# State-space and gated-recurrence layers with feed-forwards in seven-product block matmuls

A Trainium2 kernel in Tile, and a series of changes to it. Each change is traced through the code, then its result is given.

The feed-forward `ffn` computes its matrix products by a seven-product block scheme: `Left` loads and sums weight blocks in `r` tiles, splits them into float32r high and low parts, and `Unit` accumulates the three-term `mm3` products in PSUM. `Steps` first records all matmul steps and callbacks to run before them (a callback may register more), and `Steps.run` then emits them in order under `manual_schedule` for PE, DVE, Activation and SP. In later pairs product 3 is itself computed by seven smaller products over an even and an odd column tile together (`Inner`). `Hidden` stores the gated results and their sums to DRAM, and `down` loads them back for the last matrix. Tile supplies the semaphores and gives each tag a fixed number of slots (8 for `r`, 9 for `t`, 8 for `s`), released after a tile's last access.

## The inputs

The reference program's inputs, by name, type and shape:

~~~text
x_prompt: float32 [1, 1024, 1024]
x_sample: float32 [8, 1, 1024]
state_hgrn: float32 [1, 8, 4, 128, 128]
state_ssm: float32 [1, 8, 8, 64, 128]
state_conv: float32 [1, 8, 3, 1024]
meta_tokens: float32 [16, 1024]
lb_logits: float32 [2, 512]
norm_ffn1: float32 [1, 1024]
w_ffn1_gate: float32 [1, 1024, 2816]
w_ffn1_up: float32 [1, 1024, 2816]
w_ffn1_down: float32 [1, 2816, 1024]
norm_mix: float32 [1, 1024]
w_in: float32 [1, 1024, 3592]
hg_norm: float32 [1, 512]
conv_w: float32 [1, 4, 1024]
conv_b: float32 [1, 1024]
dt_bias: float32 [1, 8]
a_log: float32 [1, 8]
d_skip: float32 [1, 8]
ssm_norm: float32 [1, 512]
w_out: float32 [1, 1024, 1024]
norm_ffn2: float32 [1, 1024]
w_ffn2_gate: float32 [1, 1024, 2816]
w_ffn2_up: float32 [1, 1024, 2816]
w_ffn2_down: float32 [1, 2816, 1024]
norm_final: float32 [1024]
~~~

## The kernel

This version passes the check below. Parts that the changes do not touch are left out, as marked.

~~~python
import math
from contextlib import ExitStack
import concourse.bass as bass
import concourse.tile as tile
from concourse import mybir
from concourse.masks import make_identity
from concourse._compat import with_exitstack
F32 = mybir.dt.float32
F32R = mybir.dt.float32r
U8 = mybir.dt.uint8
AF = mybir.ActivationFunctionType
ALU = mybir.AluOpType
PSUM = bass.MemoryType.PSUM
DRAM = bass.MemoryType.DRAM
P = 128
D = 1024
KT = D // P
NM = 16
SEQ = 1024
TP = NM + SEQ
NS = 8
T = TP + NS
DFF = 2816
EPS = 1e-6
Q = T // 4
CHUNKS = [(0, 350), (350, 350), (700, 348)]
TO = T - NM
CHUNKS_O = [(NM, 344), (NM + 344, 344), (NM + 688, 344)]
CW = 350
SW = 1056
NH = 4
SLOTS = {"u": 30, "s": 8}
NC = 9
CT = [(128 * c, 128) for c in range(8)] + [(1024, 16)]
LEVELS = [1, 2, 4, 8, 16, 32, 64]
C_Q, C_F, C_I, C_G, C_Z, C_X, C_DT = 0, 512, 1024, 1536, 2048, 2560, 3584
class Pack:
    def __init__(self, K, tag="s"):
        self.K = K
        self.tag = tag
        self.left = 0
    def tile(self, shape, dt=F32):
        n = 1
        for s in shape[1:]:
            n *= s
        if n > self.left:
            self.cur = self.K.slot(self.tag)
            self.left = SW
        t = self.cur[: shape[0], SW - self.left : SW - self.left + n]
        self.left -= n
        if len(shape) == 3:
            t = t.rearrange("p (a b) -> p a b", a=shape[1])
        elif len(shape) == 4:
            t = t.rearrange("p (a b c) -> p a b c", a=shape[1], b=shape[2])
        return t
class Core:
    def __init__(self, ctx, tc):
        self.nc = tc.nc
        self.tc = tc
        ent = ctx.enter_context
        self.const = ent(tc.tile_pool(name="const", bufs=1))
        self.wsp = ent(tc.tile_pool(name="wsp", bufs=6))
        self.tmp = ent(tc.tile_pool(name="tmp", bufs=2))
        self.sml = ent(tc.tile_pool(name="sml", bufs=2))
        self.mis = ent(tc.tile_pool(name="mis", bufs=4, space=PSUM))
        self.dram = ent(tc.tile_pool(name="dr", bufs=1, space=DRAM))
        self.big = ent(tc.tile_pool(name="big", bufs=1))
        self.n = 0
        self.junk = None
        self.tokens(T)
        self.banks_ = ent(ExitStack())
        self.banks(1)
    def tokens(self, n):
        self.T, self.Q = n, n // 4
    def banks(self, n):
        self.banks_.close()
        self.acc = self.banks_.enter_context(self.tc.tile_pool(name="acc", bufs=4 // n, space=PSUM))
        self.pairs = n == 2
# ... lines 79 to 86 left out
    def uid(self, s):
        self.n += 1
        return f"{s}_{self.n}"
    def slot(self, tag, w=SW, dt=F32):
        t = self.big.tile([P, SW], dt, tag=tag, name=self.uid(tag), bufs=SLOTS[tag])
        return t[:, :w]
    def t(self, w=CW):
        t = self.tmp.tile([P, 2 * Q], F32, tag="t", name=self.uid("t"), bufs=9)
        return t[:, :w]
    def raw(self, w=512):
        t = self.tmp.tile([P, 512], F32, tag="r", name=self.uid("r"), bufs=8)
        return t[:, :w]
    def psum2(self):
        assert self.pairs
        return self.acc.tile([P, 2, 512], F32, tag="acc", name=self.uid("acc"))
    def psum(self):
        assert not self.pairs
        return self.acc.tile([P, 512], F32, tag="acc", name=self.uid("acc"))
    def psm(self):
        return self.mis.tile([P, 512], F32, tag="mis", name=self.uid("mis"))
    def pack(self, tag="s"):
        return Pack(self, tag)
    def ws(self, dt=F32R):
        return self.wsp.tile([P, 1024], dt, tag="ws", name=self.uid("ws"))
# ... lines 111 to 123 left out
    def split(self, src, hi, lo):
        self.nc.scalar.copy(hi, src)
        self.nc.vector.tensor_sub(lo, src, hi.bitcast(F32))
    def mm3(self, ps, whi, wlo, xhi, xlo, first, last, more=False):
        mm = self.nc.tensor.matmul
        mm(ps, whi, xhi, start=first, stop=False, skip_group_check=more)
        mm(ps, whi, xlo, start=False, stop=False, skip_group_check=more)
        mm(ps, wlo, xhi, start=False, stop=last, skip_group_check=more)
# ... lines 132 to 161 left out
class Norm:
    def __init__(self, K, h, spread=None):
        self.K, self.h, self.spread = K, h, spread
        self.rt = {}
        self.sq = {}
        self.newton = {}
# ... lines 168 to 171 left out
    def add(self, k, q):
        K = self.K
        hs = self.h[k][:, q * self.K.Q : q * self.K.Q + self.K.Q]
        if q not in self.sq:
            self.sq[q] = K.t(self.K.Q)
            self.an = K.nc.scalar.activation(self.sq[q], hs, AF.Square)
        else:
            t = K.t(self.K.Q)
            self.an = K.nc.scalar.activation(t, hs, AF.Square)
            K.nc.gpsimd.tensor_add(self.sq[q], self.sq[q], t)
    def begin(self, q, table=True):
        K = self.K
        if not self.spread and q // 2 not in self.rt:
            self.rt[q // 2] = K.t(2 * self.K.Q)
        ps = K.psm()
        K.nc.tensor.matmul(ps[:, :self.K.Q], K.ones[D], self.sq[q], start=True, stop=True)
        self.newton[q] = K.rstd(self.r(q), ps[:, :self.K.Q], self.K.Q, self.an if table else None)
# ... lines 189 to 191 left out
    def finish(self, q):
        self.newton[q]()
    def begin_half(self, half):
        K = self.K
# ... lines 196 to 202 left out
        def newton():
# ... lines 204 to 207 left out
            out = self.spread.tile()[:, half * 2 * self.K.Q : half * 2 * self.K.Q + 2 * self.K.Q]
            nc.vector.scalar_tensor_tensor(out, l, 3.0 * 2.0 ** (-2.0 / 3.0), r, ALU.add, ALU.mult)
        self.newton[half, half] = newton
class Spread:
    def __init__(self, K):
        self.K = K
        self.t = None
    def tile(self):
        if self.t is None:
            self.t = self.K.slot("u", self.K.T)
        return self.t
    def quarter(self, q):
        return self.tile()[:, q * self.K.Q : q * self.K.Q + self.K.Q]
    def lanes(self, n, cs):
        return self.tile().rearrange("p (c n t) -> p n c t", c=2, n=2)[:, n, cs]
def new_x(K):
    K.xhi, K.xlo = ([K.slot("u", T, F32R) for k in range(KT)] for i in range(2))
# ... lines 225 to 235 left out
ORDER = (1, 6, 2, 5, 7, 3, 4)
class Blocks:
    def __init__(self, K, half):
        self.K, self.half = K, half
        self.b, self.op = {}, {}
    def new(self, p):
        self.b[p] = self.K.slot("u", self.K.T)
        return self.b[p]
    def scaled(self, h, wcol, ps):
        for p in ps:
# ... lines 246 to 248 left out
            for k in range(4):
                self.K.nc.scalar.activation(t[:, k * self.K.Q : k * self.K.Q + self.K.Q], h[k0 + k][:, q * self.K.Q : q * self.K.Q + self.K.Q], AF.Identity, scale=wcol[:, k0 + k : k0 + k + 1])
    def sum_(self, p):
        x, y = {5: (7, 1), 6: (3, 5), 7: (3, 7), 4: (2, 6)}[p]
        x, y = self.b[x], self.b[y]
        t = self.b[p] if p == 7 else self.new(p)
        self.K.nc.vector.tensor_sub(t, x, y)
    def cast(self, p):
        hi = self.K.slot("u", self.K.T, F32R)
        self.op[p] = hi, None
        self.K.nc.scalar.copy(hi, self.b[p])
    def low(self, p):
        hi = self.op[p][0]
        lo = self.K.slot("u", self.K.T, F32R)
        self.op[p] = hi, lo
        self.K.nc.vector.tensor_sub(lo, self.b[p], hi.bitcast(F32))
def proj(K, wh, wl, evac, chunks=CHUNKS):
    for c0, w in chunks:
        ps = K.psum()[:, :w]
# ... lines 268 to 274 left out
class Fill:
    def __init__(self, K, units):
        self.K = K
        self.units = units
        self.done = set()
        self.jobs, self.period, self.n = [], 1, 0
        self.steps = self.run()
    def run(self):
        K = self.K
        def load(i):
            return [K.weights(w) for w in self.units[i][1]] if i < len(self.units) else None
        ahead = load(0)
        for i, (name, _, begin, seq) in enumerate(self.units):
            weights = ahead
            evs = begin()
            ahead = load(i + 1)
            for u, (c0, w) in seq:
                wh, wl = weights[u]
                ps = K.psum()[:, :w]
                for k in range(KT):
                    K.mm3(ps, wh[k], wl[k], K.xhi[k][:, c0 : c0 + w], K.xlo[k][:, c0 : c0 + w], k == 0, k == KT - 1)
                    if k == KT - 1:
                        evs[u](c0, w, ps)
                    yield
            self.done.add(name)
# ... lines 300 to 308 left out
class Steps:
    def __init__(self):
        self.steps = []
        self.at = {}
    def before(self, i, fn):
        self.at.setdefault(max(i, 0), []).append(fn)
    def add(self, mm, post=None):
        self.steps.append((mm, post))
    def run(self):
        for i, (mm, post) in enumerate(self.steps):
            for fn in self.at.pop(i, ()):
                fn()
            mm()
            if post:
                post()
        for i in sorted(self.at):
            for fn in self.at[i]:
                fn()
class Left:
    def __init__(self, K, srcs, n):
        self.K, self.n = K, n
        self.srcs = dict(zip((1, 7, 4, 2), srcs))
        self.raw, self.w = {}, {}
    def load(self, p):
        self.raw[p] = self.K.raw(self.n * P)
        self.K.nc.sync.dma_start(self.raw[p].rearrange("p (k c) -> p k c", k=self.n), self.srcs[p])
    def sum_(self, p):
        x, y, op = {5: (7, 4, ALU.add), 6: (5, 1, ALU.subtract), 7: (1, 7, ALU.subtract), 3: (2, 6, ALU.subtract)}[p]
        if p not in self.raw:
            self.raw[p] = self.K.raw(self.n * P)
        self.K.nc.vector.tensor_tensor(self.raw[p], self.raw[x], self.raw[y], op)
    def hi(self, p):
        self.w[p] = self.K.ws()
        self.K.nc.scalar.copy(self.w[p][:, : self.n * P], self.raw[p])
    def lo(self, p):
        w, t = self.n * P, self.w[p]
        self.K.nc.vector.tensor_sub(t[:, 512 : 512 + w], self.raw[p], t[:, :w].bitcast(F32))
    def split(self, p):
        self.hi(p)
        self.lo(p)
    def plan(self, S, s0, late, sums, order=ORDER, at=range(0, 14, 2)):
        his = [i - 4 + late for i in at]
        for ps, ds, fn in (
            ((1, 7, 4, 2), (-10, -10, -9, -9) if sums == 2 else (-11, -11, -10, -10), self.load),
            ((5, 6, 7, 3), [d + sums for d in (-7, -7, -6, -4 if sums == 2 else -5)], self.sum_),
            (order, his, self.hi),
            (order, [d + 1 for d in his], self.lo),
        ):
            for p, d in zip(ps, ds):
                S.before(s0 + d, lambda p=p, fn=fn: fn(p))
def product(K, ps, w, op, n, first, last, more=False):
    for k in range(n):
        ks = slice(k * K.Q, k * K.Q + K.Q)
        wh, wl = (w[:, o + k * P : o + k * P + P] for o in (0, 512))
        K.mm3(ps, wh, wl, op[0][:, ks], op[1][:, ks], first and k == 0, last and k == n - 1, more)
class Unit:
    def __init__(self, K, w, ops, n, post):
        self.K, self.w, self.ops, self.n, self.post = K, w, ops, n, post
        self.ps = {}
    def bank(self, p, cs, mis):
        b = {2: 1, 3: 5, 4: 7}.get(p, p)
        if (b, cs) not in self.ps:
            K = self.K
            if len(cs) == 2:
                self.ps[b, cs] = K.psum2()[:, :, :self.K.Q]
            else:
                self.ps[b, cs] = (K.psm() if mis and b == 7 else K.psum())[:, None, :self.K.Q]
        return self.ps[b, cs]
    def step(self, S, p, c, cs, mis=False):
        def mm():
            new = p in (1, 6, 5, 7)
            b = self.bank(p, cs, mis)
            product(self.K, b[:, cs.index(c)], self.w[p], self.ops[c][p], self.n, new, True, not new)
        S.add(mm, (lambda: self.post(p, slice(cs[0], cs[-1] + 1), self.bank(p, cs, mis))) if c == cs[-1] else None)
    def both(self, S):
        for p in ORDER:
            for c in range(2):
                self.step(S, p, c, (0, 1))
def halves(t):
    return t.rearrange("p (c t) -> p c t", c=2)
ORDER6 = (1, 6, 2, 5, 7, 4)
class Inner:
    def __init__(self, K, ops, op=None):
        self.K, self.ops = K, ops
        self.op = {} if op is None else op
        self.raw, self.w, self.ps = {}, {}, {}
        self.then, self.out = {}, {}
    def next(self):
        return Inner(self.K, self.ops, self.op)
    def half(self, c, h):
        n = 2 * self.K.Q
        return tuple(x[:, h * n : h * n + n] for x in self.ops[c].op[3])
    def operands(self):
        K, nc = self.K, self.K.nc
        n = 2 * K.Q
        t = K.slot("u", K.T)
        a, b, d = t[:, :n], t[:, n : 2 * n], K.slot("s", K.T)[:, :n]
        self.op.update({1: self.half(0, 0), 2: self.half(0, 1), 3: self.half(1, 1), 4: self.half(1, 0)})
        def whole(t, c, h):
            hi, lo = self.half(c, h)
            nc.vector.tensor_add(t, hi.bitcast(F32), lo.bitcast(F32))
        def cast(p, src):
            if p not in self.op:
                o = K.slot("s", K.T, F32R)
                self.op[p] = o[:, :n], o[:, n : 2 * n]
            nc.scalar.copy(self.op[p][0], src)
        def low(p, src):
            nc.vector.tensor_sub(self.op[p][1], src, self.op[p][0].bitcast(F32))
        sub = nc.vector.tensor_sub
        return [
            lambda: whole(a, 1, 0), lambda: whole(b, 0, 0), lambda: sub(b, a, b), lambda: cast(5, b), lambda: low(5, b),
            lambda: whole(d, 1, 1), lambda: sub(b, d, b), lambda: cast(6, b), lambda: low(6, b),
            lambda: sub(a, d, a), lambda: cast(7, a), lambda: low(7, a),
            lambda: whole(d, 0, 1), lambda: sub(b, d, b),
        ], [lambda: cast(4, b), lambda: low(4, b)]
    def begin(self, S, s0):
        K, nc = self.K, self.K.nc
        f, g = self.raw.pop(0), self.raw.pop(1)
        tmp = K.slot("u", K.T)
        s = tmp[:, :512]
        self.z, self.v = (tmp[:, 512 + i * K.Q : 512 + i * K.Q + K.Q] for i in range(2))
        def sums():
            nc.vector.tensor_add(s[:, :256], g[:, :256], g[:, 256:])
            nc.vector.tensor_sub(s[:, 256:], s[:, :256], f[:, :256])
        def sum7():
            nc.vector.tensor_sub(g[:, :256], f[:, :256], g[:, :256])
        def sum3():
            nc.vector.tensor_sub(f[:, 256:], f[:, 256:], s[:, 256:])
        def hi(i, src):
            self.w[i] = K.ws()
            nc.scalar.copy(self.w[i][:, : src.shape[1]], src)
        def lo(i, src):
            w = src.shape[1]
            nc.vector.tensor_sub(self.w[i][:, 512 : 512 + w], src, self.w[i][:, :w].bitcast(F32))
        for at, fn, *args in (
            (2, sums), (3, sum7), (5, hi, 0, f), (6, lo, 0, f), (6, sum3), (6, hi, 1, s), (7, lo, 1, s),
            (7, hi, 2, g), (8, lo, 2, g), (9, hi, 3, f[:, 256:]), (10, lo, 3, f[:, 256:]),
        ):
            S.before(s0 + at, lambda fn=fn, args=args: fn(*args))
    def step(self, S, *ps):
        def mm():
            for p in ps:
                self.product(p)
                self.post(p)
        S.add(mm)
    def product(self, p):
        K = self.K
        b = {2: 1, 3: 5, 4: 7}.get(p, p)
        new = b == p
        if new:
            self.ps[b] = K.psm()[:, : K.Q]
        i, o = {1: (0, 0), 2: (0, 256), 5: (1, 0), 6: (1, 256), 7: (2, 0), 4: (2, 256), 3: (3, 0)}[p]
        w, (hi, lo) = self.w[i], self.op[p]
        for k in range(2):
            wh, wl = (w[:, x + k * P : x + k * P + P] for x in (o, 512 + o))
            ks = slice(k * K.Q, k * K.Q + K.Q)
            K.mm3(self.ps[b], wh, wl, hi[:, ks], lo[:, ks], new and k == 0, k == 1, not new)
    def post(self, p):
        nc = self.K.nc
        add = nc.vector.tensor_add
        z, v, x, y = self.z, self.v, self.out[0](), self.out[1]()
        ps = self.ps[{2: 1, 3: 5, 4: 7}.get(p, p)]
        if p == 1:
            nc.scalar.copy(z, ps)
        elif p == 6:
            add(v, ps, z)
            add(y, y, v[:, None, :].broadcast_to([P, 2, self.K.Q]))
            add(x[:, 1], x[:, 1], v)
        elif p == 5:
            add(y[:, 1], ps, y[:, 1])
        else:
            t = {7: y[:, 1], 2: x[:, 0], 3: x[:, 1], 4: y[:, 0]}[p]
            add(t, ps, t)
def pair(K, S, wg, wu, f, ops, spread, hid, late_r, first=None, inner=None):
    nc = K.nc
    fs = slice(f * P, f * P + P)
    s0 = len(S.steps)
    wait = late_r > 14
    tm = {}
    left = Left(K, [wg[:, 0:4, fs], wu[:, 0:4, fs], wu[:, 4:8, fs], wg[:, 4:8, fs]], 4)
    def temp(n, cs):
        if n not in tm:
            tm[n] = halves(K.t(2 * K.Q))
        return tm[n][:, cs]
    def times_r(n, i, cs, src=None):
        t = temp(n, cs)
        nc.vector.tensor_mul(t, t if src is None else src, spread.lanes(i, cs))
        return t
    def post(p, cs, b):
        if p == 1:
            nc.scalar.copy(temp("z", cs), b)
        elif p == 6:
            nc.vector.tensor_add(temp("v", cs), b, temp("z", cs))
        elif p == 2 and (f == 0 or wait and f == 1):
            nc.scalar.copy(temp("g0", cs), b)
        elif p == 2:
            t = times_r("g0", 0, cs, b)
            nc.scalar.activation(t, t, AF.Silu)
        elif p == 5:
            nc.vector.tensor_add(temp("x", cs), b, temp("v", cs))
        elif p == 7:
            nc.vector.tensor_add(temp("u1", cs), b, temp("x", cs))
            if inner:
                times_r("u1", 1, cs)
        elif p == 3:
            nc.vector.tensor_add(temp("g1", cs), b, temp("v", cs))
            if f == 0:
                return
            if wait and f == 1:
                silu(0, cs)
            silu(1, cs)
            times_r("u1", 1, cs)
        elif inner:
            t = temp("v", cs)
            nc.vector.tensor_add(t, b, t)
            tm["u0"] = tm["v"]
            times_r("u0", 0, cs)
            product_(0, cs)
        else:
            nc.vector.tensor_add(temp("u0", cs), b, temp("v", cs))
            if f == 0:
                return
            times_r("u0", 0, cs)
            for n in range(2):
                product_(n, cs)
    def silu(n, cs):
        t = times_r(f"g{n}", n, cs)
        nc.scalar.activation(t, t, AF.Silu)
    def product_(n, cs):
        if "h" not in tm:
            tm["h"] = True
            hid.append(K.slot("s", K.T))
        nc.vector.tensor_mul(halves(hid[0][:, n * 2 * K.Q : n * 2 * K.Q + 2 * K.Q])[:, cs], temp(f"g{n}", cs), temp(f"u{n}", cs))
    if inner:
        i = f % 2
        left.plan(S, s0, 0, 2 * i, ORDER6, ((0, 2, 4, 6, 8, 12), (0, 4, 6, 8, 10, 14))[i])
        unit = Unit(K, left.w, [o.op for o in ops], 4, post)
        def both(*ps):
            for p in ps:
                for c in range(2):
                    unit.step(S, p, c, (0, 1))
        def keep():
            inner.raw[i] = left.raw[3]
        cs = slice(0, 2)
        def gate():
            tm["g1"] = tm["x"]
            silu(1, cs)
        S.before(s0, keep)
        inner.then[i] = (gate, lambda: product_(1, cs))
        inner.out[i] = lambda: temp("x", cs)
        if i == 0:
            both(1, 6, 2, 5, 7)
            inner.last = lambda: both(4)
            return
        S.before(s0 + 3, lambda: inner.begin(S, s0 + 2))
        both(1)
        inner.last()
        both(6, 2, 5, 7)
        inner.step(S, 1, 6)
        inner.step(S, 5, 7)
        both(4)
        inner.step(S, 2, 3)
        inner.step(S, 4)
        e = len(S.steps)
        for at, fn in ((0, inner.then[0][0]), (2, inner.then[1][0]), (3, inner.then[0][1]), (5, inner.then[1][1])):
            S.before(e + at, fn)
        return
    if not first:
        left.plan(S, s0, int(f == 1), 3 * int(f == 1))
        Unit(K, left.w, [o.op for o in ops], 4, post).both(S)
        return
    late = {}
    def post_first(p, cs, b):
        if p == 5:
            late[p] = b
        else:
            post(p, cs, b)
            if p == 6:
                post(5, cs, late[5])
    order = first(S, left)
    unit = Unit(K, left.w, [o.op for o in ops], 4, post_first)
    for ps_ in (order[:6], order[6:]):
        for c in range(2):
            for p in ps_:
                unit.step(S, p, c, (c,), True)
    cs = slice(0, 2)
    for i, (fn, *args) in enumerate(((silu, 0, cs), (silu, 1, cs), (times_r, "u0", 0, cs), (product_, 0, cs), (times_r, "u1", 1, cs), (product_, 1, cs))):
        S.before(s0 + late_r + i, lambda fn=fn, args=args: fn(*args))
FP = DFF // P // 2
DORDER = (1, 5, 6, 7, 3, 4, 2)
GROUPS = [(0, 4), (4, 4), (8, 3)]
class Hidden:
    def __init__(self, K):
        self.K = K
        self.d = {p: K.dram.tile([P, 2, FP, self.K.Q], F32, name=K.uid("hd")) for p in ORDER}
    def jobs(self, S, i, hid, e0, e1, inner):
        K = self.K
        t, b = {}, {}
        def block(n):
            return hid[n // 2][0][:, n % 2 * 2 * self.K.Q : n % 2 * 2 * self.K.Q + 2 * self.K.Q]
        def val(p):
            return b[p] if p in b else block({1: 0, 12: 1, 2: 2, 3: 3}[p])
        def sub(p, x, y):
            s = {5: 0, 6: 0, 7: 1, 4: 1}[p]
            if s not in t:
                t[s] = K.slot("s", self.K.T)
            o = (p in (6, 4)) * 2 * self.K.Q
            b[p] = t[s][:, o : o + 2 * self.K.Q]
            K.nc.vector.tensor_sub(b[p], val(x), val(y))
        def store(p):
            K.nc.sync.dma_start(self.d[p][:, :, i, :], halves(val(p)))
        ats = (e0 + 1, e1 + 1, e1 + 3, e1 + 5) if not inner else (e1 + 4, e1 + 6, e1 + 8, e1 + 10) if i < FP - 1 else (e1 + 4, e1 + 6, e1 + 7, e1 + 8)
        for at, args in zip(ats, ((5, 12, 1), (6, 3, 5), (7, 3, 12), (4, 2, 6))):
            S.before(at, lambda args=args: sub(*args))
            S.before(at + 2, lambda p=args[0]: store(p))
        for at, p in ((e0 + (6 if inner else 2), 1), (e1 + (7 if inner else 1), 3), (e1 + 2, 2)):
            S.before(at, lambda p=p: store(p))
    def load(self, S, p, at):
        K = self.K
        op = [{}, {}]
        def load(g, c):
            i, n = GROUPS[g]
            op[c][g] = K.slot("u", n * self.K.Q, F32R), K.slot("u", n * self.K.Q, F32R)
            K.nc.sync.dma_start(op[c][g][1].bitcast(F32), self.d[p][:, c, i : i + n].rearrange("p n t -> p (n t)"))
        def hi(g, c):
            hi, lo = op[c][g]
            K.nc.scalar.copy(hi, lo.bitcast(F32))
        def lo(g, c):
            hi, lo = op[c][g]
            K.nc.vector.tensor_sub(lo, lo.bitcast(F32), hi.bitcast(F32))
        for (g, c), l, s in zip([(g, c) for g in range(3) for c in range(2)], *at):
            S.before(l, lambda g=g, c=c: load(g, c))
            S.before(s, lambda g=g, c=c: hi(g, c))
            S.before(s + 1, lambda g=g, c=c: lo(g, c))
        return op
def down(K, S, wdv, hidden, src, h, after):
    nc = K.nc
    s0 = len(S.steps)
    hs = []
    sums, w = {}, {}
    def tiles(j):
        for _ in range(2):
            h.append(K.slot("s", K.T))
            hs.append(h[-1].rearrange("p (c n t) -> p c n t", c=2, n=2))
    def residual(o, at):
        box = []
        def load():
            box.append(K.slot("u", K.T))
            nc.sync.dma_start(box[0], src(o))
        S.before(at - 8, load)
        S.before(at, lambda: nc.vector.tensor_add(h[o], h[o], box[0]))
    for o in range(KT):
        residual(o, s0 + 74 + 5 * o)
    def pieces(p, j, g, b, tag, late=0):
        i0, n = GROUPS[g]
        raw = {}
        def load(a):
            i, o = {11: (0, 0), 12: (1, 0), 21: (0, 1), 22: (1, 1)}[a]
            raw[a] = K.raw(n * P)
            nc.sync.dma_start(raw[a].rearrange("p (k c) -> p k c", k=n), wdv[:, 2 * i0 + i : 2 * (i0 + n) : 2, (2 * j + o) * P : (2 * j + o) * P + P])
        def val(x):
            return raw[x] if x in raw else sums[j, g]
        def sum_(x, y, op):
            if p == 5:
                if (j % 2, g) == (0, 0):
# ... lines 674 to 676 left out
        def hi():
            src = val({1: 11, 7: 22, 4: 22, 2: 12}.get(p, 0))
            w[p, j, g] = K.ws() if tag is None else K.slot(tag, 1024, F32R)
            nc.scalar.copy(w[p, j, g][:, : n * P], src)
            box.append(src)
        def lo():
            t = w[p, j, g]
            nc.vector.tensor_sub(t[:, 512 : 512 + n * P], box[0], t[:, : n * P].bitcast(F32))
# ... lines 685 to 692 left out
    def matmuls(p, j, g, c, op, ps):
        product(K, ps, w[p, j, g], op[c][g], GROUPS[g][1], g == 0, g == 2)
    def post(p, j, cs, b):
        if p == 1:
            tiles(j)
            for i in range(2):
                for n in range(2):
                    nc.scalar.mul(hs[2 * j + i][:, cs, n], b, 0.5)
            return
        for i, n in {5: ((0, 1), (1, 1)), 6: ((0, 1), (1, 0), (1, 1)), 7: ((1, 0), (1, 1)), 3: ((0, 1),), 4: ((1, 0),), 2: ((0, 0),)}[p]:
            t = hs[2 * j + i][:, cs, n]
            nc.vector.scalar_tensor_tensor(t, b, 0.5, t, ALU.mult, ALU.add)
        for i, n in {3: ((0, 1), (1, 1)), 4: ((1, 0),), 2: ((0, 0),)}.get(p, ()):
            if then:
                for c in range(cs.start, cs.stop):
                    then(2 * j + i, 2 * c + n)
    for a, p in enumerate(DORDER):
# ... lines 710 to 715 left out
        if a < 6:
            for j in range(KT // 2):
                box = []
                for g in range(3):
                    pieces(p, j, g, b + 6 * j + 2 * g, None)
                    for c in range(2):
                        def mm(p=p, j=j, g=g, c=c, op=op, box=box):
                            if not box:
                                box.append(K.psum2()[:, :, :K.Q])
                            matmuls(p, j, g, c, op, box[0][:, c])
                        S.add(mm, (lambda p=p, j=j, box=box: post(p, j, slice(0, 2), box[0])) if (g, c) == (2, 1) else None)
        else:
            S.before(b, lambda: K.banks(1))
            then = after(S, h, b - 48 + 24, b + 12, b + 24)
            for j in range(KT // 2):
                for g in range(3):
                    pieces(p, j, g, b + 3 * j + g, None if j < 2 else "u", (0, 0, 1, 2, 3, 4)[3 * j + g] if j < 2 else 0)
            for c in range(2):
                for j in range(KT // 2):
                    box = []
                    for g in range(3):
                        def mm(p=p, j=j, g=g, c=c, op=op, box=box):
                            if not box:
                                box.append(K.psum()[:, :K.Q])
                            matmuls(p, j, g, c, op, box[0])
                        S.add(mm, (lambda p=p, j=j, c=c, box=box: post(p, j, slice(c, c + 1), box[0][:, None])) if g == 2 else None)
def ffn(K, wg, wu, wd, ops, spread, src, first, after, late_r):
    NF = DFF // P
    wgv = wg.rearrange("(k p) c -> p k c", p=P)
    wuv = wu.rearrange("(k p) c -> p k c", p=P)
    wdv = wd.rearrange("(f p) c -> p f c", p=P)
    E = mybir.EngineType
    with K.tc.manual_schedule(engines={E.PE, E.DVE, E.Activation, E.SP}):
        S = Steps()
        S.before(14, lambda: K.banks(2))
        hidden = Hidden(K)
        inner = Inner(K, ops)
        for i in range(NF // 2):
            hid, e = [], []
            rec = inner.next() if i >= 3 else None
            if i == 1:
                def operands(s0=len(S.steps) + 8):
                    made, late = inner.operands()
                    for n, fn in enumerate(made):
                        S.before(s0 + 3 * n, fn)
                    for n, fn in enumerate(late):
                        S.before(s0 + 56 + 3 * n, fn)
                S.before(len(S.steps) + 7, operands)
            for f in (2 * i, 2 * i + 1):
                hid.append([])
                pair(K, S, wgv, wuv, f, ops, spread, hid[-1], late_r, first if f == 0 else None, rec)
                e.append(len(S.steps))
            hidden.jobs(S, i, hid, *([late_r + 6, max(late_r + 7, e[1])] if i == 0 else e), rec)
        h = []
        down(K, S, wdv, hidden, src, h, after)
        S.run()
    return h
def constants(K, a):
    nc = K.nc
    cst = K.const
    K.ident = cst.tile([P, P], F32, name="ident")
    make_identity(nc, K.ident)
    K.ones = {}
    for n in (1, D):
        K.ones[n] = cst.tile([P, P], F32, name=f"ones{n}")
        nc.vector.memset(K.ones[n], 1.0 / n)
    K.eps = cst.tile([P, 1], F32, name="eps")
    nc.vector.memset(K.eps, EPS)
    K.lna = cst.tile([P, 1], F32, name="lna")
    nc.vector.memset(K.lna, -math.log(2.0) / 3.0)
def parameters(K, a):
# ... lines 787 to 796 left out
    first = K.const.tile([P, 8], F32, name="col1")
    K.col = K.const.tile([P, n - 8], F32, name="col")
# ... lines 799 to 806 left out
def constants_mix(K, a):
# ... lines 808 to 810 left out
    K.tri = cst.tile([P, P], F32, name="tri")
    nc.gpsimd.affine_select(K.tri, K.ones[1], pattern=[[1, P]], compare_op=ALU.is_ge, fill=0.0, base=0, channel_multiplier=-1)
    K.mid = cst.tile([P, 32], U8, name="mid")
# ... lines 814 to 816 left out
    for m in LEVELS[:5]:
        nb = 64 // m
        f = K.sml.tile([P, 64], F32, tag="mf", name=K.uid("mf"))
# ... lines 820 to 823 left out
        u = cst.tile([P, 16], U8, name=f"mask{m}")
# ... lines 825 to 828 left out
    e = K.st0.tile([P, 12])
# ... lines 830 to 835 left out
    K.lb = cst.tile([P, 4], F32, name="lb")
    K.oml = cst.tile([P, 4], F32, name="oml")
    nc.vector.tensor_mul(K.lb, e[:, 0:4], e[:, 8:12])
    nc.vector.tensor_scalar(K.oml, K.lb, -1.0, 1.0, ALU.mult, ALU.add)
    K.dtb = K.st.tile([P, 8])
    nc.sync.dma_start(K.dtb, a["dt_bias"].to_broadcast([P, 8]))
    K.an = K.st.tile([P, 8])
# ... lines 843 to 845 left out
    K.dcol = K.st.tile([P, 4])
    for hf in range(2):
        nc.sync.dma_start(K.dcol[64 * hf : 64 * hf + 64, :], a["d_skip"].rearrange("l (j f) -> f l j", f=2)[hf].to_broadcast([64, 4]))
    K.sel16 = cst.tile([16, 8], F32, name="sel16")
    s2 = K.sml.tile([16, 8], F32, tag="s2", name="s2", bufs=1)
# ... lines 851 to 857 left out
class Input:
    def __init__(self, K, a, wcol, ops, spread):
        self.K, self.wcol, self.ops, self.spread = K, wcol, ops, spread
        self.a = a
        self.raw = {}
        self.x = {}
        self.tiles = [(2 * Q * c + t0, min(P, 2 * Q - t0)) for c in range(2) for t0 in range(0, 2 * Q, P)]
        self.st = K.sml.tile([P, 3, 10], F32, tag="st0", name="st0", bufs=1)
        K.nc.vector.memset(self.st, 1.0)
        self.d = K.dram.tile([D, T], F32, name="xT")
    def load(self, *tiles):
        a = self.a
        parts = [(0, NM, a["meta_tokens"]), (NM, TP, a["x_prompt"][0]), (TP, T, a["x_sample"].rearrange("b s d -> (b s) d"))]
        for i in tiles:
            t0, n = self.tiles[i]
            self.x[i] = self.K.slot("s" if n == P else "u", w=D)[:n]
            for p0, p1, src in parts:
                r0, r1 = max(t0, p0), min(t0 + n, p1)
                if r0 < r1:
                    self.K.nc.sync.dma_start(self.x[i][r0 - t0 : r1 - t0], src[r0 - p0 : r1 - p0])
    def place(self, i):
        K = self.K
# ... lines 880 to 900 left out
    def place_k(self, k):
        K = self.K
# ... lines 903 to 908 left out
    def block(self, b, q):
        o = self.ops[q // 2]
        p = {(0, 0): 1, (0, 1): 7, (1, 0): 2, (1, 1): 3}[b, q % 2]
        if p not in o.b:
            o.new(p)
        return o.b[p].rearrange("p (k t) -> p k t", k=4)
# ... lines 915 to 918 left out
    def square(self, i):
        n = self.tiles[i][1]
        self.K.nc.scalar.activation(self.x[i], self.x[i], AF.Square, accum_out=self.st[:n, 0, i : i + 1])
    def store(self, half, bs=(0, 1)):
        dv = self.d.rearrange("(b k p) t -> b p k t", p=P, b=2)
        for q in (2 * half, 2 * half + 1):
            for b in bs:
                self.K.nc.sync.dma_start(dv[b][:, :, q * Q : q * Q + Q], self.raw[b, q])
    def rms(self):
        K = self.K
# ... lines 929 to 932 left out
    def spread_r(self, q):
        K = self.K
# ... lines 935 to 937 left out
def token_rstd(K, v, r, q):
    token_sqrt(K, v, r)
    token_newton(K, v, r, q)
def token_sqrt(K, v, r):
    K.nc.vector.tensor_scalar(v, v, 1.0 / D, EPS, ALU.mult, ALU.add)
    K.nc.scalar.activation(r, v, AF.Sqrt)
# ... lines 944 to 950 left out
def ssm_project(K, a, o):
# ... lines 952 to 954 left out
    rw = K.st0.tile([P, KT, 8])
    nc.sync.dma_start(rw, wv[:, :, C_DT : C_DT + 8])
    wd = K.sml.tile([P, KT, 16], F32R, tag="wdt", name="wdt", bufs=1)
# ... lines 958 to 972 left out
    sb = K.st0.tile([P, 8, 8, 3])
    nc.vector.tensor_copy(sb.rearrange("p k b j -> p (k b j)"), ps[:, :192])
    K.xs = []
    def unit(k):
        rt = K.slot("u", w=T + 3)
        nc.gpsimd.memset(rt[:, 0:3], 0.0)
# ... lines 979 to 985 left out
    def conv(k, rt):
# ... lines 987 to 999 left out
        cr = K.sml.tile([16, P], F32, tag="cr", name=K.uid("cr"))
# ... lines 1001 to 1009 left out
def ssm_decay(K, dtT):
# ... lines 1011 to 1015 left out
    def small(name):
        return (K.st if name in ("dt", "dta", "cum", "wdec", "ecl") else K.st0).tile([P, 80])
# ... lines 1018 to 1062 left out
    ct = K.st0.tile([72, P])
    nc.vector.tensor_copy(ct, pt[:72, :P])
    K.cumd = K.dram.tile([72, P], F32, name="cumd")
    nc.sync.dma_start(K.cumd, ct)
def ssm_scan(K, a, o, fill):
    nc = K.nc
    hts = K.pack()
    hbuf = [hts.tile([P, 512]) for _ in range(2)]
    xs, B, C = K.xs[0:4], K.xs[4:6], K.xs[6:8]
    state = {}
    def front(c):
# ... lines 1074 to 1078 left out
        ec, bt, cbm = tk.tile([P, 4, P]), tk.tile([P, 256]), tk.tile([P, 2, P])
# ... lines 1080 to 1152 left out
def ssm_samples(K, a, o, fill):
# ... lines 1154 to 1156 left out
    expd = ex.tile([8, 4, P])
    o8 = ex.tile([8, 512])
# ... lines 1159 to 1164 left out
    dT = st.tile([8, 16])
# ... lines 1166 to 1171 left out
    dec = st.tile([P, 4, 8])
    dx = st.tile([P, 4, 8])
    ys = st.tile([P, 4, 8])
# ... lines 1175 to 1180 left out
    br = st.tile([8, 512])
    nc.scalar.copy(br, pr[:8])
    bd = K.dram.tile([8, 512], F32, name="sbd")
# ... lines 1184 to 1186 left out
    state = {}
    def update(b):
        sb = K.raw().rearrange("p (j n) -> p j n", j=4)
        rw = K.raw()
        rows = rw.rearrange("p (i n) -> p i n", i=4)
        nc.sync.dma_start(sb, sv[0, b])
        nc.sync.dma_start(rw, bd[b : b + 1, :].to_broadcast([P, 512]))
        for j in range(4):
            up = K.t(P)
            nc.scalar.activation(up, rows[:, j // 2], AF.Identity, scale=dx[:, j, b : b + 1])
            nc.vector.scalar_tensor_tensor(sb[:, j], sb[:, j], dec[:, j, b : b + 1], up, ALU.mult, ALU.add)
        state[b] = sb, rows
# ... lines 1199 to 1213 left out
def ssm_gate(K, a, g):
    nc = K.nc
    wv = a["w_in"][0].rearrange("(k p) c -> p k c", p=P)
    def begin():
        def evac(y):
            def ev(c0, w, ps):
                t = K.t(w)
                nc.scalar.activation(t, ps, AF.Silu)
                nc.vector.tensor_mul(y[:, c0 : c0 + w], y[:, c0 : c0 + w], t)
            return ev
        return [evac(K.y[2 * g + i]) for i in range(2)]
# ... lines 1225 to 1241 left out
def hgrn_unit(K, a, hd, x, u, later=None):
# ... lines 1243 to 1247 left out
    def ev_q(cs, src):
        nc.scalar.activation(u[x][:, cs], src, AF.Silu)
# ... lines 1250 to 1255 left out
    def ev_v(cs, src):
        nc.scalar.copy(u[x][:, cs], src)
    act = {"q": ev_q, "f": ev_f, "v": ev_v, "g": ev_q}[x]
    def ev(c0, w, ps):
        (ev_v if later is not None else act)(slice(c0 - first, c0 - first + w), ps)
    def begin():
        u[x] = K.slot("u", w=T - first)
        if x == "q":
            nc.gpsimd.memset(u[x][:, :NM], 0.0)
        if x == "f":
            u["k"] = K.slot("u", w=T)
        if later is not None:
            cs = slice(NM if x == "q" else 0, T - first)
            later.append(lambda: act(cs, u[x][:, cs]))
        return [ev]
    return f"{x}{hd}", [wv[:, :, col : col + P]], begin, [(0, c) for c in (CHUNKS_O if x in "qg" else CHUNKS)]
def hgrn_scan(K, a, o, hd, u, fill):
    nc = K.nc
    q, f, kg, v = u["q"], u["f"], u["k"], u["v"]
    def small(tag, r, w=P):
        return K.sml.tile([r, w], F32, tag=tag, name=K.uid(tag), bufs=1)
# ... lines 1277 to 1290 left out
    vd = K.dram.tile([8, P], F32, name=K.uid("vd"))
# ... lines 1292 to 1330 left out
    for li, m in enumerate(LEVELS):
# ... lines 1332 to 1349 left out
            def copy(m=m, nb=nb, ps=ps):
                pvm = pd.rearrange("p c (b s i) -> p c b s i", s=2, i=m)[:, :, :, 1]
                nc.vector.copy_predicated(pvm, K.mask[m].rearrange("p (b i) -> p b i", i=m)[:, None].broadcast_to([P, 8, nb, m]), ps[:, :P].rearrange("p (c b i) -> p c b i", c=8, i=m))
                if m == 16:
                    for r in range(0, P, 32):
                        nc.scalar.copy(pv[r : r + 32, :, r : r + 32], pd[r : r + 32])
# ... lines 1356 to 1359 left out
            def copy8(li=li, m=m):
                nc.vector.copy_predicated(p8.rearrange("p (b s i) -> p b s i", s=2, i=m)[:, :, 1], K.mask[m][:16, 0:8].rearrange("p (b i) -> p b i", i=m), s8[:16, 8 * li : 8 * li + 8].rearrange("p (b i) -> p b i", i=m))
# ... lines 1362 to 1368 left out
        fn = fp.tile([P, n])
# ... lines 1370 to 1428 left out
def hgrn_out(K, hd, pieces, g, tag, fill):
# ... lines 1430 to 1442 left out
    nc.vector.tensor_mul(g, g, r)
def out_proj(K, a, h, part, ops, half, after=None):
    wv = a["w_out"][0].rearrange("(b s k p) c -> s p b k c", p=P, s=2, b=2)[part]
    for u in range(4):
# ... lines 1447 to 1458 left out
def store_tokens(K, o, i, yt):
    for r0, nr, dst in token_rows(i, o["y_prompt"][0], o["y_sample"].rearrange("b s d -> (b s) d")):
        K.nc.sync.dma_start(dst, yt[r0 : r0 + nr])
class Final:
    def __init__(self, K, o, h, nf, i):
        self.K, self.o, self.h, self.nf, self.i = K, o, h, nf, i
        self.t0, self.n = P * i, min(P, self.K.T - P * i)
    def begin(self):
        K, n = self.K, self.n
        self.st = K.sml.tile([P, 4], F32, tag="ssq", name=K.uid("ssq"))
        self.yt = K.slot("u", D)
        self.ps = []
        for b in range(2):
            ps = K.psm()
            for k in range(4):
                K.nc.tensor.transpose(ps[:n, k * P : (k + 1) * P], self.h[4 * b + k][:, self.t0 : self.t0 + n], K.ident)
            K.nc.scalar.activation(self.yt[:n, 512 * b : 512 * b + 512], ps[:n], AF.Square, accum_out=self.st[:n, b : b + 1])
            self.ps.append(ps)
# ... lines 1477 to 1487 left out
class LastFinal:
    def __init__(self, K, o, h, nf, tiles):
        self.K, self.o, self.h, self.nf, self.tiles = K, o, h, nf, tiles
    def transpose(self, ps, c, k, i):
        self.K.nc.tensor.transpose(ps[:, c * P : c * P + P], self.h[k][:, P * i : P * i + P], self.K.ident)
    def square(self, j, ps, c0, c1, part):
        self.K.nc.scalar.activation(self.yt[j][:, 512 + c0 * P : 512 + c1 * P], ps[:, c0 * P : c1 * P], AF.Square, accum_out=self.st[:, part, j : j + 1])
    def first(self):
        K = self.K
        self.st = K.sml.tile([P, 6, 3], F32, tag="ssl", name="ssl", bufs=1)
# ... lines 1498 to 1527 left out
def body(ctx, tc, a, o):
    nc = tc.nc
    K = Core(ctx, tc)
# ... lines 1531 to 1533 left out
    hsp = K.dram.tile([D, T], F32, name="hspill")
# ... lines 1535 to 1537 left out
    def before(S, i, *fns):
        for fn in fns:
            S.before(i, (lambda fn=fn: fn[0](*fn[1:])))
# ... lines 1541 to 1606 left out
    def from1(o):
        return x.d[o * P : (o + 1) * P, :]
    def after1(S, h, e3, e0, e1):
        nm = Norm(K, h)
        def x_mix(q):
            jobs.extend(plain_x(K, nm, wnm, q))
        jobs = []
        def some(n):
            for _ in range(n):
                if jobs:
                    jobs.pop(0)()
        def spill(half):
            cs = slice(half * 2 * Q, half * 2 * Q + 2 * Q)
            for k in range(KT):
# ... lines 1621 to 1640 left out
    md = K.dram.tile([D // 2, TO], F32, name="mspill")
    def spill(i, t):
        nc.sync.dma_start(md[i * P : (i + 1) * P, :], t)
# ... lines 1644 to 1710 left out
    hd2 = [K.dram.tile([P, TO], F32, name=K.uid("hd")) for k in range(KT)]
    def keep2(half):
        for k in range(KT):
            cs = slice(half * 2 * K.Q, half * 2 * K.Q + 2 * K.Q)
# ... lines 1715 to 1725 left out
    def first2(S, w):
# ... lines 1727 to 1773 left out
        return 1, 5, 2, 6, 7, 3, 4
    def after3(S, h, e3, e0, e1):
        nf = []
        def norm_w():
# ... lines 1778 to 1791 left out
_INS = [
# ... lines 1793 to 1796 left out
_OUTS = [
# ... lines 1798 to 1806 left out
def kernel(**inputs):
# ... lines 1808 to 1813 left out
    for name in _INS:
        x = _np.ascontiguousarray(inputs[name])
        arrays[f"in_{name}_dram"] = x
        a[name] = nc.dram_tensor(f"in_{name}_dram", x.shape, mybir.dt.from_np(x.dtype), kind="ExternalInput").ap()
    for i, (name, shape) in enumerate(_OUTS):
        o[name] = nc.dram_tensor(f"out_{i}_dram", shape, F32, kind="ExternalOutput").ap()
# ... lines 1820 to 1824 left out
~~~

## The check

Each version is built for the chip and then run in the instruction-level simulator with its race detector on. The run must end, and the outputs must be finite and agree with the reference within bounds. A version can fail by a data race (a PSUM bank conflict among them), a semaphore race, a deadlock, NaN or inf, wrong values, a read of memory that it has not written, or a refusal by the build. The simulator fills memory that was never written with NaN and refuses most reads of bytes that still belong to an earlier tile. Tile gives a tile its slot at its first write; tiles of one tag take their slots in the order in which the code first writes them, while other ready work may be reordered; a deadlock over slots is found when the kernel is built.

## Change 1, to the kernel above

~~~diff
--- before.py
+++ after.py
@@ -346,11 +346,12 @@
     def split(self, p):
         self.hi(p)
         self.lo(p)
-    def plan(self, S, s0, late, sums, order=ORDER, at=range(0, 14, 2)):
-        his = [i - 4 + late for i in at]
+    def plan(self, S, s0, late, sums, order=ORDER, last=0):
+        n = len(order)
+        his = [2 * i - 4 + late + last * (i == n - 1) for i in range(n)]
         for ps, ds, fn in (
-            ((1, 7, 4, 2), (-10, -10, -9, -9) if sums == 2 else (-11, -11, -10, -10), self.load),
-            ((5, 6, 7, 3), [d + sums for d in (-7, -7, -6, -4 if sums == 2 else -5)], self.sum_),
+            ((1, 7, 4, 2), (-11, -11, -10, -10), self.load),
+            ((5, 6, 7, 3), [d + sums for d in (-7, -7, -6, -5)], self.sum_),
             (order, his, self.hi),
             (order, [d + 1 for d in his], self.lo),
         ):
@@ -541,7 +542,7 @@
         nc.vector.tensor_mul(halves(hid[0][:, n * 2 * K.Q : n * 2 * K.Q + 2 * K.Q])[:, cs], temp(f"g{n}", cs), temp(f"u{n}", cs))
     if inner:
         i = f % 2
-        left.plan(S, s0, 0, 2 * i, ORDER6, ((0, 2, 4, 6, 8, 12), (0, 4, 6, 8, 10, 14))[i])
+        left.plan(S, s0, 0, 0, ORDER6, 2 * i)
         unit = Unit(K, left.w, [o.op for o in ops], 4, post)
         def both(*ps):
             for p in ps:
@@ -553,24 +554,21 @@
         def gate():
             tm["g1"] = tm["x"]
             silu(1, cs)
-        S.before(s0, keep)
+        S.before(s0 - 4, keep)
         inner.then[i] = (gate, lambda: product_(1, cs))
         inner.out[i] = lambda: temp("x", cs)
         if i == 0:
-            both(1, 6, 2, 5, 7)
-            inner.last = lambda: both(4)
+            both(*ORDER6)
             return
-        S.before(s0 + 3, lambda: inner.begin(S, s0 + 2))
-        both(1)
-        inner.last()
-        both(6, 2, 5, 7)
+        S.before(s0 + 1, lambda: inner.begin(S, s0))
+        both(1, 6, 2, 5, 7)
         inner.step(S, 1, 6)
         inner.step(S, 5, 7)
         both(4)
         inner.step(S, 2, 3)
         inner.step(S, 4)
         e = len(S.steps)
-        for at, fn in ((0, inner.then[0][0]), (2, inner.then[1][0]), (3, inner.then[0][1]), (5, inner.then[1][1])):
+        for at, fn in enumerate((inner.then[0][0], inner.then[1][0], inner.then[0][1], inner.then[1][1])):
             S.before(e + at, fn)
         return
     if not first:
@@ -617,11 +615,11 @@
             K.nc.vector.tensor_sub(b[p], val(x), val(y))
         def store(p):
             K.nc.sync.dma_start(self.d[p][:, :, i, :], halves(val(p)))
-        ats = (e0 + 1, e1 + 1, e1 + 3, e1 + 5) if not inner else (e1 + 4, e1 + 6, e1 + 8, e1 + 10) if i < FP - 1 else (e1 + 4, e1 + 6, e1 + 7, e1 + 8)
+        ats = (e0 + 1, e1 + 1, e1 + 3, e1 + 5) if not inner else (e1 + 4, e1 + 5, e1 + 7, e1 + 9) if i < FP - 1 else (e1 + 4, e1 + 5, e1 + 6, e1 + 7)
         for at, args in zip(ats, ((5, 12, 1), (6, 3, 5), (7, 3, 12), (4, 2, 6))):
             S.before(at, lambda args=args: sub(*args))
             S.before(at + 2, lambda p=args[0]: store(p))
-        for at, p in ((e0 + (6 if inner else 2), 1), (e1 + (7 if inner else 1), 3), (e1 + 2, 2)):
+        for at, p in ((e0 + 2, 1), (e1 + (5 if inner else 1), 3), (e1 + 2, 2)):
             S.before(at, lambda p=p: store(p))
     def load(self, S, p, at):
         K = self.K
@@ -752,15 +750,15 @@
         inner = Inner(K, ops)
         for i in range(NF // 2):
             hid, e = [], []
-            rec = inner.next() if i >= 3 else None
+            rec = inner.next() if i >= 2 else None
             if i == 1:
-                def operands(s0=len(S.steps) + 8):
+                def operands(s0=len(S.steps)):
                     made, late = inner.operands()
                     for n, fn in enumerate(made):
-                        S.before(s0 + 3 * n, fn)
+                        S.before(s0 + 5 + 2 * n + n // 4, fn)
                     for n, fn in enumerate(late):
-                        S.before(s0 + 56 + 3 * n, fn)
-                S.before(len(S.steps) + 7, operands)
+                        S.before(s0 + 36 + 2 * n, fn)
+                S.before(len(S.steps) + 4, operands)
             for f in (2 * i, 2 * i + 1):
                 hid.append([])
                 pair(K, S, wgv, wuv, f, ops, spread, hid[-1], late_r, first if f == 0 else None, rec)
~~~

The change restages the two-level product: `Left.plan`, `keep`, `inner.begin`, `operands` and the `Hidden.jobs` steps move, the deferred `inner.last` goes, and inner pairs start at `i >= 2`. Two things are to be checked: whether every plain pair has finished product 3 before `cast(4, b)` overwrites `half(1, 0)`, and whether the live `r` tiles fit their 8 slots in the new order.

In `operands`, `s0` is the first step of pair 2. A plain pair adds 14 steps, so pairs 2 and 3 fill `s0` to `s0 + 27`, and pair 3's product 3, sixth in `ORDER`, stands at `s0 + 24` and `s0 + 25`. From pair 4 on, `ORDER6` has no 3. `b` is final at `s0 + 34`, `cast(4, b)` runs at `s0 + 36`, and inner products start at `s0 + 50`. Every plain reader of `half(1, 0)` precedes the overwrite, and Tile orders the two.

Count steps from an even inner pair's start; its odd pair starts at 12, the next even pair at 28. By step 2 `lo` has freed the even pair's 1, 6 and 2; its 5, 7, 4 and 3 plus four odd loads make eight `r` tiles. `lo(5)` at 3 and `lo(7)` at 5 precede the odd `sum_(5)` and `sum_(6)`; `lo(4)` at 7 precedes `sum_(3)`: eight again. `begin` frees the odd 3 at 20 and the even 3 at 22, so the next pair's loads and sums meet at most seven. From step 11 on the releases fall where the kernel above has them, so `down` meets nothing new. Same-step `plan` callbacks run in registration order, earlier pair first.

Verdict: it passes the check.

Result: the version passed the check.

## Change 2, on top of change 1

~~~diff
--- before.py
+++ after.py
@@ -389,13 +389,10 @@
     return t.rearrange("p (c t) -> p c t", c=2)
 ORDER6 = (1, 6, 2, 5, 7, 4)
 class Inner:
-    def __init__(self, K, ops, op=None):
+    def __init__(self, K, ops):
         self.K, self.ops = K, ops
-        self.op = {} if op is None else op
         self.raw, self.w, self.ps = {}, {}, {}
         self.then, self.out = {}, {}
-    def next(self):
-        return Inner(self.K, self.ops, self.op)
     def half(self, c, h):
         n = 2 * self.K.Q
         return tuple(x[:, h * n : h * n + n] for x in self.ops[c].op[3])
@@ -404,7 +401,7 @@
         n = 2 * K.Q
         t = K.slot("u", K.T)
         a, b, d = t[:, :n], t[:, n : 2 * n], K.slot("s", K.T)[:, :n]
-        self.op.update({1: self.half(0, 0), 2: self.half(0, 1), 3: self.half(1, 1), 4: self.half(1, 0)})
+        self.op = {1: self.half(0, 0), 2: self.half(0, 1), 3: self.half(1, 1), 4: self.half(1, 0)}
         def whole(t, c, h):
             hi, lo = self.half(c, h)
             nc.vector.tensor_add(t, hi.bitcast(F32), lo.bitcast(F32))
@@ -750,7 +747,7 @@
         inner = Inner(K, ops)
         for i in range(NF // 2):
             hid, e = [], []
-            rec = inner.next() if i >= 2 else None
+            rec = inner if i >= 2 else None
             if i == 1:
                 def operands(s0=len(S.steps)):
                     made, late = inner.operands()
~~~

The change drops `Inner.next` and lets all inner pairs share one `Inner` object, whose `op` is now assigned inside `operands`. Two things are to be checked: whether the `raw` entries that `begin` pops belong to the pair being run, and whether `self.out[0]()` and `self.out[1]()`, called in `Inner.post` during `S.run()`, return the `x` temps of that same pair.

`keep` and `begin` are callbacks, so they touch `raw` during `S.run()`. Counted from the even pair's first step, the two `keep` calls run at -4 and 8, `begin` at 13, and the next group's first `keep` at 24. The two entries that `begin` pops belong to the running group.

`inner.out[i] = lambda: temp("x", cs)` is executed inside `pair` itself, and `ffn` calls `pair` for all 22 values of `f` before `S.run()`. With one `Inner`, the nine groups from `i = 2` to `10` write the same two keys, and the closures of pairs 20 and 21 remain.

The first `inner.step(S, 1, 6)` belongs to pair 5. `post(1)` calls both closures; neither `tm` holds an `"x"` yet, so `temp` makes two new `t` tiles, and `post(1)` writes only `z`. `post(6)` then executes `add(y, y, v[:, None, :]...)`, where `y` is pair 21's `"x"`, written by nothing so far. Its slot is one of the nine that earlier `t` tiles have used, and the add reads bytes that still belong to such a tile.

Verdict: it reads memory that it has not written, or goes out of bounds.

Result: the version read memory that it had not written, or went out of bounds.

~~~text
RuntimeError: Attempt to read data for sbuf tensor t_272_1863 (id: 224) accessed memory that's potentially conflicting with
  - t_232_1538 (line 94, id: 191)
~~~

## Change 3, to the kernel above

~~~diff
--- before.py
+++ after.py
@@ -349,8 +349,8 @@
     def plan(self, S, s0, late, sums, order=ORDER, at=range(0, 14, 2)):
         his = [i - 4 + late for i in at]
         for ps, ds, fn in (
-            ((1, 7, 4, 2), (-10, -10, -9, -9) if sums == 2 else (-11, -11, -10, -10), self.load),
-            ((5, 6, 7, 3), [d + sums for d in (-7, -7, -6, -4 if sums == 2 else -5)], self.sum_),
+            ((1, 7, 4, 2), (-11, -11, -10, -10), self.load),
+            ((5, 6, 7, 3), [d + sums for d in (-7, -7, -6, -5)], self.sum_),
             (order, his, self.hi),
             (order, [d + 1 for d in his], self.lo),
         ):
@@ -541,7 +541,7 @@
         nc.vector.tensor_mul(halves(hid[0][:, n * 2 * K.Q : n * 2 * K.Q + 2 * K.Q])[:, cs], temp(f"g{n}", cs), temp(f"u{n}", cs))
     if inner:
         i = f % 2
-        left.plan(S, s0, 0, 2 * i, ORDER6, ((0, 2, 4, 6, 8, 12), (0, 4, 6, 8, 10, 14))[i])
+        left.plan(S, s0, 0, 0, ORDER6, ((0, 2, 4, 6, 8, 12), (0, 4, 6, 8, 10, 14))[i])
         unit = Unit(K, left.w, [o.op for o in ops], 4, post)
         def both(*ps):
             for p in ps:
@@ -553,7 +553,7 @@
         def gate():
             tm["g1"] = tm["x"]
             silu(1, cs)
-        S.before(s0, keep)
+        S.before(s0 - 4, keep)
         inner.then[i] = (gate, lambda: product_(1, cs))
         inner.out[i] = lambda: temp("x", cs)
         if i == 0:
~~~

The change gives inner pairs the same load and sum offsets in `Left.plan` as plain pairs, passes `sums` as 0, and moves `keep` to `s0 - 4`. Two things are to be checked: whether `left.raw[3]` is set by `sum_` before `keep` reads it, and whether each new `r` tile finds one of the 8 slots released by work earlier in engine order.

In each inner pair `sum_(3)` is registered at `s0 - 5` and `keep` at `s0 - 4`. `Steps.run` reaches the former a step earlier, so `left.raw[3]` exists when `keep` reads it.

Count steps from an even inner pair's start; the odd pair starts at 10. After `lo(1)` at -3 and `lo(6)` at -1 the even pair holds 2, 5, 7, 4 and 3. The odd loads come at -1 and 0, four tiles, nine in all. The ninth is a DMA on SP, and the even `lo(2)` at step 1 frees its slot: eight.

At step 3 the even `lo(5)` leaves seven, and the odd `sum_(5)` takes the eighth slot. `sum_(6)`, in the same step, needs a ninth. The holders are the even 7, 4 and 3 and the odd 1, 7, 4, 2 and 5. The next release is the even `lo(7)` at step 5, a DVE instruction; the even 4 waits for `lo(4)` at 9, the even 3 for `begin`'s reads. DVE keeps code order, so `sum_(6)` waits for an instruction queued behind it. PSUM posts on DVE stop too, and PE runs out of `acc` slots.

Verdict: it deadlocks.

Result: the version deadlocked.

~~~text
DeadlockException: Deadlock detected!
Tile p8_1537_12084 (needed by I-12085, InstMemset from kernel.py::1313) is waiting for a slot of tag 'p8' of pool 'sml' (bufs=1); all of that tag's slots are held by p8_1379_10913.
Tile r_287_2003 (needed by I-2004, InstTensorTensor from kernel.py::339) is waiting for a slot of tag 'r' of pool 'tmp' (bufs=8); all of that tag's slots are held by r_256_1758, r_259_1776, r_269_1860, r_274_1923, r_275_1925, r_279_1947, r_280_1949, r_286_2001.
Tile acc_293_2056 (needed by I-2057, InstMatmult from kernel.py::129) is waiting for a slot of tag 'acc' of pool 'acc' (bufs=2); all of that tag's slots are held by acc_281_1951, acc_284_1984.
If the tiles on a line above must be live at the same time, raise bufs= for their tag or give some of them another tag.
  line 1820, in kernel: with _tile.TileContext(nc) as tc:
~~~

## Change 4, on top of change 1

~~~diff
--- before.py
+++ after.py
@@ -560,7 +560,7 @@
         if i == 0:
             both(*ORDER6)
             return
-        S.before(s0 + 1, lambda: inner.begin(S, s0))
+        S.before(s0 + 2, lambda: inner.begin(S, s0))
         both(1, 6, 2, 5, 7)
         inner.step(S, 1, 6)
         inner.step(S, 5, 7)
~~~

The change calls `inner.begin(S, s0)` before step `s0 + 2` instead of `s0 + 1`, with the offsets inside `begin` unchanged. Two things are to be checked: whether every callback that `begin` registers, `sums` at `s0 + 2` included, is run by `Steps.run` before its consumers, and whether `inner.raw` still holds both this group's tiles when `begin` pops them.

`Steps.run` takes a step's callbacks with `self.at.pop(i, ())` before calling them. `begin` now runs inside the list popped for `s0 + 2`, and for its first entry, `sums`, it calls `S.before(s0 + 2, ...)`. That creates a new list under a key already passed; only the closing `for i in sorted(self.at)` loop runs it, after every step. The other entries, from `s0 + 3` on, run in place.

`keep` set `inner.raw` at `s0 - 4` for this pair and earlier for the even one; the next `keep` comes at `s0 + 12`, so both tiles are there to pop. But `sums` still has to read both, so pair 4's and pair 5's product-3 tiles keep two of the eight `r` slots.

Pair 6 starts at `s0 + 16`. It loads four tiles at `s0 + 5` and `s0 + 6`, and `sum_(5)` and `sum_(6)` at `s0 + 9` fill the eight. Its `sum_(3)` at `s0 + 11` needs a ninth. The next release, `lo(1)` at `s0 + 13`, is behind it on DVE, and `sums` is at the end: DVE is stuck. `sum3` and `hi` would also read an unwritten `s`, but the build stops first.

Verdict: it deadlocks.

Result: the version deadlocked.

~~~text
DeadlockException: Deadlock detected!
Tile p8_1540_12096 (needed by I-12097, InstMemset from kernel.py::1311) is waiting for a slot of tag 'p8' of pool 'sml' (bufs=1); all of that tag's slots are held by p8_1382_10925.
Tile r_272_1871 (needed by I-1872, InstTensorTensor from kernel.py::339) is waiting for a slot of tag 'r' of pool 'tmp' (bufs=8); all of that tag's slots are held by r_214_1380, r_239_1596, r_254_1754, r_255_1756, r_258_1775, r_259_1777, r_266_1830, r_267_1832.
If the tiles on a line above must be live at the same time, raise bufs= for their tag or give some of them another tag.
  line 1818, in kernel: with _tile.TileContext(nc) as tc:
~~~
